# A change to a kernel

A Trainium2 kernel in raw Bass. Each change is traced through the code before it is run; then its result is given, and at the end why.

## The inputs

From the reference program:

~~~python
D_MODEL = 1024
BATCH = 1
SEQ = 256
DEPTH = 1
CTX_LEN = 256
GRID_W = 64
D_RNN = 1024
RNN_HEADS = 4
RNN_HEAD_DIM = D_RNN // RNN_HEADS
CONV_W = 4
LRU_C = 8.0
D_POOL = 1024
POOL_WINDOWS = (2, 4, 8, 16)
POOL_GROUP = D_POOL // len(POOL_WINDOWS)
IN_COLS = 2 * D_RNN + D_POOL + 2 * D_MODEL
N_EXPERTS = 32
TOP_K = 4
D_FF = 1024
SWIGLU_LIMIT = 7.0
SWIGLU_ALPHA = 1.702
EPS = 1e-6
kernel_name = 'hybrid_rglru_pool_moe_block'
_drawn_inputs = setup_inputs
def setup_inputs(seed: int = 0) -> dict:
    key = jax.random.key(seed)
    ks = iter(jax.random.split(key, 40))
    f32 = jnp.float32
    L = DEPTH
    def nrm(shape, scale):
        return jax.random.normal(next(ks), shape, f32) * scale
    def gain(shape):
        return 1.0 + 0.05 * jax.random.normal(next(ks), shape, f32)
    u = jax.random.uniform(next(ks), (L, 2, D_RNN), f32, minval=0.9, maxval=0.999)
    a0 = u ** (1.0 / LRU_C)
    lam = jnp.log(a0) - jnp.log1p(-a0)
    return {
        'x': nrm((BATCH, SEQ, D_MODEL), 1.0),
        'c': nrm((BATCH, D_MODEL), 1.0),
        'ctx': nrm((BATCH, CTX_LEN, D_MODEL), 1.0),
        'c_ctx': nrm((D_MODEL,), 1.0),
        'w_mod': nrm((L, D_MODEL, 6 * D_MODEL), 0.5 * D_MODEL ** -0.5),
        'b_mod': nrm((L, 6 * D_MODEL), 0.02),
        'norm_pre_mix': gain((L, D_MODEL)),
        'norm_post_mix': gain((L, D_MODEL)),
        'norm_pre_ffn': gain((L, D_MODEL)),
        'norm_post_ffn': gain((L, D_MODEL)),
        'w_in': nrm((L, D_MODEL, IN_COLS), D_MODEL ** -0.5),
        'conv_w': nrm((L, CONV_W, D_RNN), CONV_W ** -0.5),
        'conv_b': nrm((L, D_RNN), 0.02),
        'lru_wa': nrm((L, 2, RNN_HEADS, RNN_HEAD_DIM, RNN_HEAD_DIM), RNN_HEAD_DIM ** -0.5),
        'lru_ba': nrm((L, 2, D_RNN), 0.02),
        'lru_wx': nrm((L, 2, RNN_HEADS, RNN_HEAD_DIM, RNN_HEAD_DIM), RNN_HEAD_DIM ** -0.5),
        'lru_bx': nrm((L, 2, D_RNN), 0.02),
        'lru_lambda': lam,
        'pool_w': nrm((L, len(POOL_WINDOWS), POOL_GROUP, POOL_GROUP), POOL_GROUP ** -0.5),
        'pool_scale': 1.0 + 0.1 * jax.random.normal(next(ks), (L, D_POOL), f32),
        'w_rnn_proj': nrm((L, D_RNN, D_MODEL), D_RNN ** -0.5),
        'w_pool_proj': nrm((L, D_POOL, D_MODEL), D_POOL ** -0.5),
        'w_out': nrm((L, D_MODEL, D_MODEL), D_MODEL ** -0.5),
        'router_w': nrm((L, D_MODEL, N_EXPERTS), D_MODEL ** -0.5),
        'router_b': nrm((L, N_EXPERTS), 0.01),
        'exp_w1': nrm((L, N_EXPERTS, D_MODEL, 2 * D_FF), D_MODEL ** -0.5),
        'exp_b1': nrm((L, N_EXPERTS, 2 * D_FF), 0.02),
        'exp_w2': nrm((L, N_EXPERTS, D_FF, D_MODEL), D_FF ** -0.5),
        'exp_b2': nrm((L, N_EXPERTS, D_MODEL), 0.02),
    }
def setup_inputs(seed=0):
    import zlib
    import numpy as np
    out = dict(_drawn_inputs(seed))
    spreads = {}
    factors = {'norm_post_ffn': 4.13, 'lru_ba': 8.0, 'lru_bx': 8.0, 'exp_b1': 8.0, 'exp_b2': 8.0}
    for name, (base, spread) in spreads.items():
        noise = np.random.default_rng([zlib.crc32(name.encode()), seed]).standard_normal(out[name].shape)
        drawn = base * np.exp(spread * noise) if base else spread * noise
        out[name] = __import__('jax').numpy.asarray(drawn.astype(out[name].dtype))
    for name, factor in factors.items():
        out[name] = (out[name] * factor).astype(out[name].dtype)
    return out
~~~

## The kernel

This version passes the check below. Parts that the changes do not touch are left out, as marked.

~~~python
from contextlib import ExitStack
import numpy as np
import concourse.bass as bass
from concourse import mybir
F32 = mybir.dt.float32
BF16 = mybir.dt.bfloat16
I32 = mybir.dt.int32
U32 = mybir.dt.uint32
ALU = mybir.AluOpType
ACT = mybir.ActivationFunctionType
AX = mybir.AxisListType
ds = bass.ds
P = 128
D = 1024
KT = D // P
# ... lines 16 to 18 left out
TT = SEQ // P
# ... lines 20 to 22 left out
PAD = 8
PROW = ROW + 2 * PAD
CONV = 4
E = 32
# ... lines 27 to 33 stand in the diff
TWICE = 15
FOURS = [q for q in range(6, E - 2) if not TWICE <= q <= TWICE + 5]
NP = E + 1
FIXED = NP - 2
LAST = (E - 2) * CPI
ITEMS = NP + MORE
EPS = 1e-6
# ... lines 41 to 43 left out
CW = KT * CHUNK
BANK = 512
HALF = 512
# ... lines 47 to 68 left out
def front_plan():
    plan = [("xt", n, "V") for n in range(4)] + [("vec", 0, "V")] + [("xt", n, "A") for n in range(4, 8)]
    plan += [("xr", j, "A") for j in range(4)]
    for s in range(2 * HEADS):
        plan += [("lru", s, None), ("xr", s + 4, "A") if s < 4 else ("xp", s - 4, "A")]
    for kind in ("gg", "mr", "mp"):
        plan += [(kind, c, "A") for c in range(4)]
    plan += [("pw", g, "A") for g in range(4)]
    plan += [("rs", n, "A") for n in range(6)]
# ... lines 78 to 84 stand in the diff
    with ctx:
        def sb(name, shape, dt=F32):
            return ctx.enter_context(nc.sbuf_tensor(name, shape, dt))
        def sem(name):
            return ctx.enter_context(nc.semaphore(name))
        arena = sb("arena", [P, NSLOT * CW])
        def slot(n, w=CW):
            return arena[:, n * CW:n * CW + w]
        vtokb = sb("vtokb", [P, 2048])
        x1b = sb("x1b", [P, 2048])
        temps_at = -(-nc.sbuf_base // 32) * 32
        temps = sb("temps", [P, 4096])
        RB_at = -(-nc.sbuf_base // 32) * 32
        RB = sb("RB", [P, 1408])
        hot = sb("hot", [P, 512])
        b2buf = sb("b2buf", [P, D])
        g2row = sb("g2row", [P, D])
        psum = [ctx.enter_context(nc.psum_tensor(f"bank{b}", [P, BANK], F32)) for b in range(8)]
        ident = sb("ident", [P, P])
        ones = sb("ones", [P, P])
        upper = sb("upper", [P, P])
        slotno = sb("slotno", [P, 512])
        ecol = sb("ecol", [P, 96])
# ... lines 108 to 114 left out
        small = sb("small", [P, 160])
        lamw = sb("lamw", [P, 8 * 16])
        amod = sb("amod", [P, 2 * KT])
        stat = sb("stat", [P, 32])
# ... lines 119 to 122 left out
        rw = sb("rw", [P, KT * E])
        rb = sb("rb", [P, E])
        sh2T = sb("sh2T", [P, KT])
        tabE = sb("tabE", [1, ITEMS], I32)
        tabR = sb("tabR", [1, ITEMS], I32)
        more = sb("more", [1, 1], I32)
        rank = sb("rank", [P, TT * E])
        comb = sb("comb", [P, TT * E])
# ... lines 131 to 134 left out
        m2 = slot(M2)
        ypT = temps[:, 2048:4096].rearrange("p (j t) -> p j t", j=KT)
        mgT = m1.rearrange("p (j t) -> p j t", j=KT)
        hT = vtokb[:, :].rearrange("p (j t) -> p j t", j=KT)
# ... lines 139 to 144 stand in the diff
        modrow = [temps[:, g * 256:(g + 1) * 256] for g in range(2)]
        modw = [slot(n).rearrange("p (k n) -> p k n", k=4) for n in MOD_SLOTS]
        iotaI = nc.alloc_sbuf_tensor_at("iotaI", [P, 512], I32, offset=RB_at)
        acc = [slot(ACC), slot(ACC + 1)]
        row = {"g1": slot(ROWS_AT, D), "sc2": arena[:, ROWS_AT * CW + D:(ROWS_AT + 1) * CW], "sh2": b2buf[:, :], "g2": g2row[:, :]}
        ACC_ROWS = [("g1", "sh2"), ("sc2", "g2")]
# ... lines 151 to 156 left out
        xrp = RB[:, 0:4 * CP].rearrange("p (b s t) -> p b s t", b=2, s=2)
# ... lines 158 to 162 left out
        brow = {g: arena[:, TMP * CW + n * D:TMP * CW + (n + 1) * D] for n, g in enumerate(("g1", "sh2", "sc2", "g2"))}
        nrow = {g: arena[:, TMP * CW + (n + 4) * D:TMP * CW + (n + 5) * D] for n, g in enumerate(("g1", "sc2", "g2"))}
        wpair = [arena[:, n * CW:(n + 2) * CW] for n in PAIRS]
        w1_at = [w.rearrange("p (r n) -> p r n", r=2) for w in wpair]
        w2_at = [w.rearrange("p (r n) -> p r n", r=4) for w in wpair]
        sh2rw = RB[:, 0:KT * E].rearrange("p (k e) -> p k e", k=KT)
# ... lines 169 to 179 stand in the diff
        inc = RB[0:MORE, 864:896]
        combT = RB[0:E, 896:1152]
        posr = RB[0:MORE, 1152:1248].rearrange("p (r e) -> p r e", r=3)
        exc = RB[0:MORE, 1248:1280]
        look = RB[0:MORE, 192:384].rearrange("p (q n) -> p q n", q=2)
        tabf = RB[0:MORE, 384:386]
        turn = RB[0:MORE, 448:480]
# ... lines 187 to 193 stand in the diff
        selw = hot[:, 0:256].rearrange("p (t c) -> p t c", t=TT)
        gt = hot[:, 256:512]
        sel = gt[:, 0:128].rearrange("p (t c) -> p t c", t=TT)
        xg = temps[:, 0:512].rearrange("p (h j c) -> p h j c", h=2, j=4)
        xgt = temps[:, 512:1024]
        glu, sg, lin, yS = (vtokb[:, q * HALF:(q + 1) * HALF] for q in range(4))
        actT = sg.rearrange("p (h j c) -> p h j c", h=2, j=4)
        actf = lin
        vpart = [nc.alloc_sbuf_tensor_at(f"vpart{n}", [P, 2 * D], BF16, offset=temps_at + at)[:, :].rearrange("p (t d) -> p t d", t=TT)
# ... lines 203 to 211 left out
        xres_landed, b2_landed = sem("xres_landed"), sem("b2_landed")
# ... lines 213 to 217 left out
        modrow_ready, coef_read, wo_landed, wo_done = (
            sem(n) for n in ("modrow_ready", "coef_read", "wo_landed", "wo_done"))
# ... lines 220 to 227 left out
        g2_part, g2_summed, g2_ready, y_half = (sem(n) for n in ("g2_part", "g2_summed", "g2_ready", "y_half"))
        sh2_turned, sh2_ready, rb_summed, w_ready, gather_half = (
            sem(n) for n in ("sh2_turned", "sh2_ready", "rb_summed", "w_ready", "gather_half"))
# ... lines 231 to 235 left out
        job_done = sem("job_done")
        read_act, read_dve = sem("read_act"), sem("read_dve")
# ... lines 238 to 245 left out
        ssq2_ready, var2, root2, x1_ready, v_ready, ssq3_ready, var3, root3 = (
            sem(n) for n in ("ssq2_ready", "var2", "root2", "x1_ready", "v_ready", "ssq3_ready", "var3", "root3"))
        neg_max, exps_ready, mask_ready, comb_ready = (
            sem(n) for n in ("neg_max", "exps_ready", "mask_ready", "comb_ready"))
        table_ready, table_done, items_ready = sem("table_ready"), sem("table_done"), sem("items_ready")
        sel_ready, selw_ready, gather_done = sem("sel_ready"), sem("selw_ready"), sem("gather_done")
        glu_ready, sig_ready, act_ready = sem("glu_ready"), sem("sig_ready"), sem("act_ready")
        spread_done, gt_ready, y_ready, scatter_done = (
# ... lines 254 to 259 stand in the diff
        read_at = []
        for kind, n, reader in plan:
            if kind == "lru":
                continue
            number[kind, n] = len(read_at)
# ... lines 265 to 267 left out
        TAIL_BANK = {("rk", 0): 6, ("vt", 2): 0, ("vt", 3): 1, ("lg", 1): 7, ("rk", 1): 6}
        BANK_AFTER = {("rk", 0): ("vt", 1), ("lg", 1): ("lg", 0), ("rk", 1): ("rk", 0)}
        def bank_of(kind, n):
            return psum[TAIL_BANK.get((kind, n), 4 + number[kind, n] % 4)]
        def read_of(kind, n):
            reader, count = read_at[number[kind, n]]
            return (read_act if reader == "A" else read_dve), count
# ... lines 275 to 359 left out
        def _(sp):
            def load_expert(q, e, c):
                s = (q * CPI + c) % WSLOTS
                sp.dma_start((w1_at if c < 4 else w2_at)[s], expert_src(e, c)).then_inc(expert_landed[s], 16)
            def load_by_four(q, e, c):
# ... lines 365 to 367 left out
                elif is_double(q, c):
                    to = arena[:, (PAIRS[s] - 2) * CW:(PAIRS[s] + 2) * CW].rearrange("p (r n) -> p r n", r=4)
                    sp.dma_start(to, four_rows(e, c)).then_inc(expert_landed[s], 16)
                else:
                    r = 2 * (1 - c % 2)
                    sp.dma_start(w1_at[s], four_rows(e, c)[:, r:r + 2, :]).then_inc(expert_landed[s], 16)
            def load_last(e, c):
# ... lines 375 to 380 left out
                sp.dma_start(to[:, 0:m, :], src[:, 0:m, :]).then_inc(tail_half[c], 16)
                if c == 5:
                    sp.dma_start(to[:, 2:3, :], src[:, 2:3, :]).then_inc(tail_third, 16)
                    m = 3
                sp.dma_start(to[:, m:, :], src[:, m:, :]).then_inc(expert_landed[s], 16)
            def load_refill(e, c):
                sp.wait_ge(half_used, 1)
                sp.dma_start(w1_at[0][:, 0:1, :], expert_src(e, c)[:, 0:1, :]).then_inc(half_landed, 16)
                sp.wait_ge(w_used, 1)
                sp.dma_start(w1_at[0][:, 1:2, :], expert_src(e, c)[:, 1:2, :]).then_inc(expert_landed[0], 16)
            def load_mod(g):
                for n in range(4):
                    r = slice(n * 256, (n + 1) * 256)
                    for w in range(2):
                        o = w * D + g * HALF
                        sp.dma_start(modw[2 * (2 * g + n // 2) + w][:, n % 2 * 2:n % 2 * 2 + 2, :],
                                     w_mod[r, o:o + HALF].rearrange("(k p) n -> p k n", p=P)).then_inc(mod_landed[4 * g + n], 16)
            for t in range(4):
                src = I["ctx" if t < 2 else "x"][0, t % 2 * P:(t % 2 + 1) * P, :]
                sp.dma_start(xin[:, t, :], src).then_inc(tokens_landed[t], 16)
            load_vectors(sp, (ROWS1 + ROWS2)[1::2])
            for n, parts in enumerate(chunks):
                if n < 2:
                    load_mod(n)
                if n >= RING:
                    sp.wait_ge(*chunk_used(n - RING))
                at = RING_SLOTS[n % RING] * CW
                for src, o in parts:
# ... lines 409 to 414 left out
                    sp.dma_start(dst, src).then_inc(ring_landed[n % RING], 16)
                if n == chunk_no["pp", 2]:
                    sp.wait_ge(job_done, number["mp", 3] + 1)
                    load_expert(0, 0, 0)
                if n == chunk_no["pp", 3]:
                    sp.wait_ge(job_done, number["pw", 3] + 1)
                    load_expert(0, 0, 1)
                if n == chunk_no["rp", 0]:
                    sp.wait_ge(job_done, number["rs", 5] + 1)
                    sp.wait_ge(g2_part, 1)
                    for c in range(4):
                        sp.dma_start(wo_w[c], I["w_out"][0, c * 256:(c + 1) * 256, :].rearrange(
                            "(k p) n -> p k n", p=P)).then_inc(wo_landed, 16)
            sp.wait_ge(rows_ready, 1)
            load_expert(0, 0, 2)
            load_expert(0, 0, 3)
            sp.wait_ge(*chunk_used(chunk_no["rp", 1]))
            sp.wait_ge(*chunk_used(chunk_no["rp", 2]))
            load_expert(1, 1, 0)
            sp.wait_ge(*chunk_used(chunk_no["rp", 3]))
            load_expert(1, 1, 1)
            sp.dma_start(x1, I["x"][0].rearrange("(t p) d -> p t d", p=P)).then_inc(xres_landed, 16)
            sp.wait_ge(wo_done, 2 * TT)
# ... lines 438 to 445 stand in the diff
                    sp.wait_ge(items_ready, 1)
                e = q if q < FETCHED else sp.value_load(tabE[0:1, q + (q > TWICE):q + (q > TWICE) + 1], min_val=0, max_val=E - 1)
                for c in range(CPI):
# ... lines 449 to 451 left out
                    if n > 0 and not (c and is_double(q, c - 1)):
                        n += int(is_double(q, c))
                        sp.wait_ge(w_used, place_done(n // CPI) * CPI + n % CPI + 1)
# ... lines 455 to 460 left out
            last_item = sp.value_load(more[0:1, 0:1], min_val=0, max_val=MORE - 1) + (NP - 1)
            with sp.Fori(NP - 1, last_item + 1) as i:
                e = sp.value_load(tabE[0:1, ds(i, 1)], min_val=0, max_val=E - 1)
                for c in range(CPI):
                    sp.wait_ge(w_used, (i - 1) * CPI + (c + 1))
                    load_last(e, c)
            for t in range(TT):
                for half in range(2):
                    r = slice(half * HALF, (half + 1) * HALF)
                    sp.wait_ge(out_ready, 2 * t + half + 1)
                    sp.dma_start(out[0, t * P:(t + 1) * P, r], x1[:, t, r]).then_inc(out_written, 16)
            sp.wait_ge(out_written, 16 * 2 * TT)
        @block.gpsimd
        def _(pool):
            g = nc.gpsimd
            chain = [0]
            def link(ins):
                chain[0] += 1
                ins.then_inc(pool_chain, 1)
                pool.wait_ge(pool_chain, chain[0])
# ... lines 481 to 491 left out
            g.tensor_tensor(unit[:, :], unit[:, :], ident[:, 3 * E:4 * E], ALU.add).then_inc(unit_ready, 1)
# ... lines 493 to 506 left out
            for n in range(16):
# ... lines 508 to 510 left out
                if n >= GM_EARLY:
                    pool.wait_ge(job_done, number["gg", 0] + 1 + (n - GM_EARLY))
# ... lines 513 to 515 left out
            for g_row, c in (("g1", 2), ("sh2", 3), ("sc2", 4), ("g2", 5)):
                pool.dma_start(brow[g_row], xrows(I["b_mod"][0:1, c * D:(c + 1) * D])).then_inc(brow_landed, 16)
# ... lines 518 to 528 left out
            def bias_rows_of(e):
                g.tensor_copy(bsel[:, :], unit[:, ds(e, 1)].broadcast_to([P, SLOTS])).then_inc(bsel_ready, 1)
# ... lines 531 to 546 left out
        def _(pe):
            mm = nc.tensor.matmul
            job = [0]
            def start_job(kind, n):
                m = job[0]
                if (kind, n) in TAIL_BANK:
                    if (kind, n) in BANK_AFTER:
                        pe.wait_ge(*read_of(*BANK_AFTER[kind, n]))
                    else:
                        pe.wait_ge(v_ready, 1)
                    return bank_of(kind, n)
                if m >= 4:
                    reader, count = read_at[m - 4]
                    pe.wait_ge(read_act if reader == "A" else read_dve, count)
                return psum[4 + m % 4]
            def end_job(ins):
                job[0] += 1
                ins.then_inc(job_done, 1)
# ... lines 565 to 568 left out
            def wo(t, h, k0=0, k1=KT):
                for k in range(k0, k1):
                    last = mm(psum[2 * t + h][:, :], mgT[:, k, t * P:(t + 1) * P],
                              wo_w[k // 2][:, k % 2, h * HALF:(h + 1) * HALF], start=(k == 0), stop=(k == KT - 1))
                if k1 == KT:
                    last.then_inc(wo_done, 1)
            def fill(b, n, w=BANK):
# ... lines 576 to 584 stand in the diff
                pe.wait_ge(*read_of("vt", 0))
                bank_read(4)
                bias_products()
            def bias_products():
                for q in range(4):
                    h = q % 2
                    mm(psum[4 + q // 2][h * SLOTS:(h + 1) * SLOTS, :], bsel[:, :], b1p[:, q * HALF:(q + 1) * HALF],
                       start=True, stop=False)
            def bank_read(b):
                pe.wait_ge(*read_of(*max((key for key in number if bank_of(*key) is psum[b]), key=lambda key: number[key])))
            def mod_columns(g):
                for k in range(KT):
                    n = 2 * g + k // 4
                    if g == 0 and k == 6:
                        pe.wait_ge(consts_ready, 2)
                        fill(psum[3], 1, 256)
# ... lines 601 to 618 left out
            for kind, n, _ in plan:
# ... lines 620 to 682 left out
                elif kind in ("xp", "gg", "mr", "mp", "rp", "pp"):
                    if kind == "rp" and n == 0:
                        pe.wait_ge(yrnn_ready, 1)
                    if kind == "rp" and n == 3:
                        pe.wait_ge(gates_read, 2 * HEADS)
                        pe.wait_ge(sh2_ready, 1)
                        mm(psum[3][:, 0:E], ones[:, :], sh2sum, start=True, stop=True).then_inc(rb_summed, 1)
                    if kind == "pp" and n == 0:
                        pe.wait_ge(read_act, read_at[number["pw", 3]][1])
# ... lines 692 to 708 left out
                elif kind == "rs":
                    pe.wait_ge(gm_done, 16)
                    end_job(mm(b[:, :], ones[:, :], acc[n // 4][:, n % 4 * HALF:(n % 4 + 1) * HALF], start=True, stop=True))
                elif kind == "vt":
                    t, q = n // 2, n % 2
                    if n == 0:
# ... lines 715 to 719 left out
                        wo(0, 0, 6, KT)
                        wo(0, 1)
                        wo(1, 0)
                        pe.wait_ge(rb_summed, 2)
# ... lines 724 to 736 stand in the diff
                        wo(1, 1, 2, 6)
                        pe.wait_ge(late_landed, 16 * 2)
                    for k in range(KT):
                        if k % 4 == 0:
                            pe.wait_ge(*read_of("vt", 2 * n + k // 4))
                        last = mm(b[:, 0:E], vT[:, k, n * P:(n + 1) * P], rw[:, k * E:(k + 1) * E],
                                  start=(k == 0), stop=(k == KT - 1))
                    end_job(last)
                elif kind == "rk" and n == 0:
                    wo(1, 1, 6, KT)
# ... lines 747 to 753 stand in the diff
                    end_job(mm(b[:, 0:E], upper[:, :], mask[:, 1, :], start=False, stop=True))
                    pe.wait_ge(g2_ready, 2)
                    mm(psum[2][:, 0:E], ones[:, :], mask[:, 0, :], start=True, stop=False)
                    mm(psum[2][:, 0:E], ones[:, :], mask[:, 1, :], start=False, stop=True).then_inc(cnt_done, 1)
            def turn_weights():
                pe.wait_ge(comb_ready, 1)
                pe.wait_ge(*read_of("vt", 2))
                for t in range(TT):
# ... lines 762 to 768 stand in the diff
                    if q:
# ... lines 770 to 775 stand in the diff
            def first_turn(q):
                pe.wait_ge(xgt_ready, q + 1)
                if q:
                    bank_read(7)
                for j in range(2 * q, 2 * q + 2):
                    last = nc.tensor.transpose(psum[1 + 6 * q][:, j * P:(j + 1) * P], xgt[:, q * 256 + j % 2:q * 256 + 256:2], ident[:, :])
# ... lines 782 to 934 left out
            pe.wait_ge(*read_of("vt", 3))
# ... lines 936 to 946 left out
        def _(act):
# ... lines 948 to 950 left out
            def link(ins):
                chain[0] += 1
                ins.then_inc(act_chain, 1)
                act.wait_ge(act_chain, chain[0])
            def job_of(kind, n):
                act.wait_ge(job_done, number[kind, n] + 1)
                return bank_of(kind, n)
            act.wait_ge(consts_ready, 1)
            a.activation(small[:, 100:102], ones[:, 0:2], ACT.Sqrt)
            for t in range(4):
                act.wait_ge(tokens_landed[t], 16)
                a.activation(temps[:, 2048:3072], xin[:, t, :], ACT.Square, accum_out=stat[:, t:t + 1]).then_inc(ssq_ready, 1)
                act.wait_ge(ssq_ready, t + 1)
                if t % 2:
                    act.wait_ge(rstd_var, t // 2 + 1)
                    a.activation(stat[:, 7 + t:9 + t], stat[:, 3 + t:5 + t], ACT.Sqrt).then_inc(rstd_root, 1)
            a.activation(small[:, 102:104], ones[:, 0:2], ACT.Tanh)
            act.wait_ge(*read_of("vec", 0))
            a.activation(small[:, 0:16], vecT[:, 0:16], ACT.Tanh, scale=0.5).then_inc(silu_th, 1)
            for n in range(4, 8):
                b = job_of("xt", n)
                t, q = n // 2, n % 2
                a.activation(uT[:, 4 * q:4 * q + 4, t * P:(t + 1) * P], b[:, :].rearrange("p (j t) -> p j t", j=4),
                             ACT.Copy).then_inc(read_act, 1)
            act.wait_ge(lam_abs, 1)
            a.activation(lamw[:, 16:32], lamw[:, 0:16], ACT.Exp, scale=-1.0).then_inc(lam_exp, 1)
            for g in range(2):
                act.wait_ge(mod_ready, g + 1)
                act.wait_ge(read_act, read_at[number["xt", 7]][1])
                act.wait_ge(read_dve, read_at[number["xt", 3]][1])
# ... lines 981 to 989 left out
            act.dma_start(rb[:, :], I["router_b"].broadcast_to([P, E])).then_inc(late_landed, 16)
            act.wait_ge(consts_ready, 2)
            def take_xr(j):
# ... lines 993 to 995 left out
                a.activation(xrp[:, j % 2, :, 2:2 + CTX], b[:, :].rearrange("p (s t) -> p s t", s=2),
                             ACT.Copy).then_inc(read_act, 1)
# ... lines 998 to 1000 left out
            for s in range(2 * HEADS):
# ... lines 1002 to 1021 left out
                else:
# ... lines 1023 to 1027 left out
                    ins.then_inc(read_act, 1)
            for c in range(4):
                b = job_of("gg", c)
                a.activation(x1b[:, c * 512:(c + 1) * 512], b[:, :], ACT.Copy).then_inc(read_act, 1)
            act.wait_ge(read_act, read_at[number["gg", 3]][1])
            a.activation(x1b[:, :], x1b[:, :], ACT.Gelu_apprx_tanh).then_inc(gelu_ready, 1)
            for kind, dst in (("mr", m1), ("mp", m2)):
                if kind == "mp":
                    act.wait_ge(gm_done, GM_EARLY)
                for c in range(4):
                    b = job_of(kind, c)
                    a.activation(dst[:, c * 512:(c + 1) * 512], b[:, :], ACT.Tanh, scale=0.5).then_inc(read_act, 1)
            for gi in range(4):
                b = job_of("pw", gi)
                for j in range(2):
                    c = COL["pool_scale"] + 2 * gi + j
                    ins = a.activation(ypT[:, 2 * gi + j, :], b[:, j * SEQ:(j + 1) * SEQ], ACT.Copy,
                                       scale=vecT[:, c:c + 1])
                ins.then_inc(read_act, 1)
            for n in range(6):
                b = job_of("rs", n)
                r = row[ACC_ROWS[n // 4][n % 4 // 2]]
                a.activation(r[:, n % 2 * HALF:(n % 2 + 1) * HALF], b[:, :], ACT.Copy).then_inc(read_act, 1)
            a.activation(stat[:, 16:18], ones[:, 0:2], ACT.Sqrt).then_inc(act_warm, 1)
            act.wait_ge(act_warm, 1)
            act.wait_ge(rows_ready, 1)
            for kk in range(KT):
                act.dma_start(sh2T[:, kk:kk + 1], row["sh2"][0:1, kk * P:(kk + 1) * P]).then_inc(sh2_turned, 16)
            act.wait_ge(merged_ready, 4)
            def square_mix(t, h):
                act.wait_ge(wo_done, 2 * t + h + 1)
# ... lines 1059 to 1067 stand in the diff
                    a.activation(scratch[:, h * HALF:(h + 1) * HALF], x1[:, t, h * HALF:(h + 1) * HALF], ACT.Square,
                                 accum_out=small[:, 68 + n:69 + n]).then_inc(ssq3_ready, 1)
# ... lines 1070 to 1094 stand in the diff
                    act.wait_ge(gather_half, q + 1)
                    a.activation(xgt[:, r], psum[3 - q][:, r], ACT.Copy).then_inc(xgt_ready, 1)
                for q in range(2):
                    act.wait_ge(xT_done, q + 1)
                    a.activation(xg[:, :, 2 * q:2 * q + 2, :], psum[1 + 6 * q][:, q * 256:(q + 1) * 256].rearrange(
                        "p (j h c) -> p h j c", j=2, h=2), ACT.Copy).then_inc(xg_ready, 1)
            def take_tokens(n):
                act.wait_ge(gather_done, n)
                b = psum[6]
                a.activation(xgt, b[:, :], ACT.Copy).then_inc(xgt_ready, 1)
                act.wait_ge(xT_done, n + 2)
                b = psum[4]
                a.activation(xg, b[:, :].rearrange("p (j h c) -> p h j c", j=4, h=2), ACT.Copy).then_inc(xg_ready, 1)
            def item(i, last=False):
# ... lines 1109 to 1113 left out
                a.activation(gt, psum[5][:, 0:SEQ], ACT.Copy).then_inc(gt_ready, 1)
                if last:
                    a.activation(small[:, 40:42], ones[:, 0:2], ACT.Sqrt).then_inc(act_warm, 1)
                    for q in range(2):
                        act.wait_ge(y_half, q + 1)
                        a.activation(yS[:, q * 256:(q + 1) * 256], psum[6 + q][:, 0:256], ACT.Copy).then_inc(y_ready, 1)
                    return
                act.wait_ge(w_used, i * CPI + CPI)
# ... lines 1122 to 1128 stand in the diff
                a.activation(vpart[1][:, t, :], vtok[:, t, :], ACT.Copy).then_inc(mid_ready, 1)
            for i in range(FIXED):
                item(i)
            act.wait_ge(items_ready, 1)
# ... lines 1133 to 1136 left out
            def square_out(t, half):
# ... lines 1138 to 1141 left out
                a.activation(glu, psum[2 * t + half][:, :], ACT.Square,
                             accum_out=small[:, 32 + n:33 + n]).then_inc(ssq4_ready, 1)
                act.wait_ge(ssq4_ready, 2 * t + (1 if half else 2))
            def root_out(t):
                act.wait_ge(var4, t + 1)
                a.activation(small[:, 40 + t:41 + t], small[:, 38 + t:39 + t], ACT.Sqrt).then_inc(root4, 1)
# ... lines 1148 to 1155 left out
        def _(dve):
            v = nc.vector
            chain = [0]
            def link(ins):
                chain[0] += 1
                ins.then_inc(dve_chain, 1)
                dve.wait_ge(dve_chain, chain[0])
            def job_of(kind, n):
                dve.wait_ge(job_done, number[kind, n] + 1)
                return bank_of(kind, n)
            def col(name, n=0, w=1):
                return vecT[:, COL[name] + n:COL[name] + n + w]
            def take_turned(n):
                t, q = n // 2, n % 2
                b = job_of("xt", n)
                v.tensor_copy(uT[:, 4 * q:4 * q + 4, t * P:(t + 1) * P], b[:, :].rearrange("p (j t) -> p j t", j=4)).then_inc(read_dve, 1)
            for h in range(2):
                dve.wait_ge(ssq_ready, 2 * h + 2)
                v.tensor_scalar(stat[:, 4 + 2 * h:6 + 2 * h], stat[:, 2 * h:2 * h + 2], 1.0 / D, EPS, ALU.mult, ALU.add).then_inc(rstd_var, 1)
                dve.wait_ge(rstd_root, h + 1)
                link(v.reciprocal(stat[:, 8 + 2 * h:10 + 2 * h], stat[:, 8 + 2 * h:10 + 2 * h]))
                for t in range(2 * h, 2 * h + 2):
                    v.tensor_scalar(xin[:, t, :], xin[:, t, :], stat[:, 8 + t:9 + t], None, ALU.mult).then_inc(tok_scaled, 1)
# ... lines 1179 to 1183 left out
            v.tensor_copy(vecT[:, :], b[:, 0:NVEC]).then_inc(read_dve, 1)
# ... lines 1185 to 1196 left out
            def take_mod(g):
# ... lines 1198 to 1209 left out
                dve.wait_ge(read_act, read_at[number["xt", 7]][1])
                dve.wait_ge(read_dve, read_at[number["xt", 3]][1])
# ... lines 1212 to 1236 left out
            def conv(j):
                dve.wait_ge(read_act, read_at[number["xr", j]][1])
# ... lines 1239 to 1302 left out
            for gi in range(4):
                dve.wait_ge(read_act, read_at[number["xp", gi]][1])
# ... lines 1305 to 1328 left out
            v.tensor_tensor(g2row[:, :], acc[1][:, D:2 * D], nrow["g2"], ALU.mult)
            link(v.tensor_tensor(brow["g2"][0:1, :], brow["g2"][0:1, :], nrow["g2"][0:1, :], ALU.mult))
            v.tensor_tensor(g2row[0:1, :], g2row[0:1, :], brow["g2"][0:1, :], ALU.add).then_inc(g2_part, 1)
            dve.wait_ge(read_act, read_at[number["rs", 5]][1])
            for g in ("g1", "sh2", "sc2"):
                ins = v.tensor_tensor(row[g], row[g], brow[g], ALU.add)
            link(ins)
# ... lines 1336 to 1341 stand in the diff
                    dve.wait_ge(read_act, read_at[number["mp", 3]][1])
                b = job_of("pp", c)
                v.scalar_tensor_tensor(m2[:, r], m2[:, r], 1.0, b[:, :], ALU.add, ALU.mult).then_inc(read_dve, 1)
            dve.wait_ge(sh2_turned, 16 * KT)
            dve.wait_ge(late_landed, 16 * 2)
            sh = sh2T[:, :].rearrange("p (k e) -> p k e", e=1).broadcast_to([P, KT, E])
            link(v.tensor_tensor(sh2rw, rw[:, :].rearrange("p (k e) -> p k e", k=KT), sh, ALU.mult))
            v.tensor_reduce(sh2sum, sh2rw.rearrange("p k e -> p e k"), AX.X, ALU.add).then_inc(sh2_ready, 1)
            for c in range(4):
                r = slice(c * 512, (c + 1) * 512)
                b = job_of("rp", c)
                v.scalar_tensor_tensor(m1[:, r], m1[:, r], 1.0, b[:, :], ALU.add, ALU.mult).then_inc(read_dve, 1)
                dve.wait_ge(read_dve, read_at[number["rp", c]][1])
# ... lines 1355 to 1357 left out
            def one_hot(e, r, to=selp):
                for t in range(TT):
                    ins = v.tensor_scalar(to[:, t, :], slotno[:, ds(r * 128, SLOTS)], rank[:, ds(e + t * E, 1)], None,
                                          ALU.is_equal)
                ins.then_inc(sel_ready, 1)
            def weighted(e, r):
                for t in range(TT):
# ... lines 1365 to 1402 stand in the diff
                v.scalar_tensor_tensor(lg[:, t, :], b[:, 0:E], stat[:, 26 + t:27 + t], rb[:, :],
# ... lines 1404 to 1414 stand in the diff
                dve.wait_ge(mask_ready, t + 1)
                ins = v.scalar_tensor_tensor(rank_v[:, t, :], b[:, 0:E], 1.0, mask[:, t, :], ALU.add, ALU.mult)
# ... lines 1417 to 1442 stand in the diff
            for r in range(3):
                ins = v.tensor_scalar(ovr[:, r, :], cnt, float(SLOTS * (r + 1)), None, ALU.is_gt)
            link(ins)
            num = ecol[0:MORE, 0:E]
            link(v.tensor_tensor(turn, ovr[:, 0, :], num, ALU.mult))
            link(v.tensor_reduce(pick, turn, AX.X, ALU.max))
# ... lines 1449 to 1451 left out
            link(v.scalar_tensor_tensor(ovr[:, 0, :], num, pick, ovr[:, 0, :], ALU.not_equal, ALU.mult))
            v.tensor_scalar(turn, num, pick, back, ALU.is_equal, ALU.mult)
            v.tensor_scalar(same, num, pick, None, ALU.is_equal)
            link(v.tensor_scalar(place, num, float(TWICE), away, ALU.is_equal, ALU.mult))
# ... lines 1456 to 1469 left out
            v.tensor_reduce(tabf, look, AX.X, ALU.add).then_inc(table_ready, 1)
# ... lines 1471 to 1476 left out
            for t in range(TT):
                dve.wait_ge(high_ready, t + 1)
                v.tensor_tensor(vtok[:, t, :], vtok[:, t, :], vpart[0][:, t, :], ALU.subtract).then_inc(rest_ready, 1)
            for t in range(TT):
                dve.wait_ge(mid_ready, t + 1)
                v.tensor_tensor(vpart[2][:, t, :], vtok[:, t, :], vpart[1][:, t, :], ALU.subtract).then_inc(low_ready, 1)
# ... lines 1483 to 1537 left out
            def variance(t):
                dve.wait_ge(ssq4_ready, 2 * t + 2)
                then(v.tensor_tensor(small[:, 36 + t:37 + t], small[:, 32 + t:33 + t], small[:, 34 + t:35 + t], ALU.add))
                v.tensor_scalar(small[:, 38 + t:39 + t], small[:, 36 + t:37 + t], 1.0 / D, EPS, ALU.mult, ALU.add).then_inc(var4, 1)
# ... lines 1542 to 1548 left out
            dve.wait_ge(g2_ready, 2)
# ... lines 1550 to 1575 left out
~~~

## The check

Each version is built for the chip and then run in the instruction-level simulator with its race detector on. The run must end, and the outputs must be finite and agree with the reference within bounds. A version can fail by a data race, a semaphore race, a deadlock, NaN or inf, wrong values, a read of memory that it has not written, or a refusal by the build. The simulator fills memory that was never written with NaN and refuses most reads of bytes that still belong to an earlier tile. The race detector takes semaphore waits and drains, with what follows from them, as order. Queue order serves between TensorE's matmuls and transposes, except in the row-tile case below; on another engine it does not order a compute instruction's write after an earlier compute instruction's read, whatever the distance. It also counts as data races, when nothing orders them, two engines on one PSUM bank and 32-partition quadrant, reads included; two matmuls from different row tiles of one tiling mode into one bank and quadrant; and two Pool instructions in which different Q7 cores both read or both write the same 16 partitions, the cores being counted from each operand's start partition. A wait on an engine's compute instruction covers its earlier compute instructions. Most reads of SBUF or PSUM bytes last written under another tensor's name are refused, padding included.

## Change 1, to the kernel above

~~~diff
--- before.py
+++ after.py
@@ -27,7 +27,7 @@
 TOPK = 4
 SLOTS = 64
 MORE = 16
-FILL = (3, 1, 2)
+NEVER = 3.0e38
 CPI = 6
 SECOND_BIAS = 9
 FETCHED = 2
@@ -78,7 +78,7 @@
     plan += [("pp", c, "V") for c in range(4)]
     plan += [("rp", c, "V") for c in range(4)]
     for t in range(TT):
-        plan += [("vt", 2 * t, "A"), ("vt", 2 * t + 1, "A"), ("lg", t, "V"), ("rk", t, "V")]
+        plan += [("vt", 2 * t, "A"), ("vt", 2 * t + 1, "V" if t else "A"), ("lg", t, "V"), ("rk", t, "V")]
     return plan
 def build(nc, I, out):
     ctx = ExitStack()
@@ -139,6 +139,7 @@
         gT = x1b[:, :].rearrange("p (j t) -> p j t", j=KT)
         x1 = x1b[:, :].rearrange("p (t d) -> p t d", t=TT)
         vtok = vtokb[:, :].rearrange("p (t d) -> p t d", t=TT)
+        g1sc2 = hot[:, :]
         mG = temps[:, 2048:4096].rearrange("p (t d) -> p t d", t=TT)
         vT = temps[:, 0:2048].rearrange("p (j t) -> p j t", j=KT)
         scratch = slot(M2, D)
@@ -169,11 +170,10 @@
         sh2sum = RB[:, KT * E:KT * E + E]
         lg = RB[:, 0:64].rearrange("p (t e) -> p t e", t=TT)
         mx = RB[:, 64:80].rearrange("p (t k) -> p t k", t=TT)
-        ixf = RB[:, 80:96].rearrange("p (t k) -> p t k", t=TT)
         ew = RB[:, 96:104].rearrange("p (t k) -> p t k", t=TT)
         mask = RB[:, 128:192].rearrange("p (t e) -> p t e", t=TT)
-        oh = RB[:, 192:448].rearrange("p (t k e) -> p t k e", t=TT, k=TOPK)
-        ohw = RB[:, 448:704].rearrange("p (t k e) -> p t k e", t=TT, k=TOPK)
+        lgr = RB[:, 192:256].rearrange("p (t e) -> p t e", t=TT)
+        ex = RB[:, 256:320].rearrange("p (t e) -> p t e", t=TT)
         cnt = RB[0:MORE, 704:736]
         ovr = RB[0:MORE, 736:832].rearrange("p (r e) -> p r e", r=3)
         ovs = RB[0:MORE, 832:864]
@@ -187,7 +187,6 @@
         place = RB[0:MORE, 480:512]
         same = RB[0:MORE, 544:576]
         pick, away, back = (RB[0:MORE, 512 + n:513 + n] for n in range(3))
-        ixu = sb("ixu", [P, 16], U32)
         b2s = b2buf[0:E, :]
         rank_v = rank[:, :].rearrange("p (t e) -> p t e", t=TT)
         comb_v = comb[:, :].rearrange("p (t e) -> p t e", t=TT)
@@ -254,6 +253,7 @@
             sem(n) for n in ("spread_done", "gt_ready", "y_ready", "scatter_done"))
         ssq4_ready, var4, root4, out_ready = sem("ssq4_ready"), sem("var4"), sem("root4"), sem("out_ready")
         act_warm = sem("act_warm")
+        left_read = sem("left_read")
         act_chain, dve_chain, pool_chain, tail_chain = sem("act_chain"), sem("dve_chain"), sem("pool_chain"), sem("tail_chain")
         plan = front_plan()
         number, reads = {}, {"A": 0, "V": 0}
@@ -438,8 +438,9 @@
             load_expert(1, 1, 2)
             load_expert(0, 0, 4)
             sp.wait_ge(ssq3_ready, 2 * TT)
-            sp.wait_ge(v_ready, TT)
+            sp.wait_ge(x1_ready, 2 * TT)
             load_expert(0, 0, 5)
+            sp.wait_ge(v_ready, TT + 1)
             sp.dma_start(b2s, I["exp_b2"][0]).then_inc(b2_landed, 16)
             for q in range(1, E - 1):
                 if q == FETCHED:
@@ -576,9 +577,14 @@
                 for _ in range(n):
                     mm(b[:, 0:w], ones[:, :], slotno[:, 0:w], start=True, stop=True)
             def sum_g2(h):
-                pe.wait_ge(x1_ready, 3)
+                if h:
+                    pe.wait_ge(ssq2_ready, 2 * TT)
+                    pe.wait_ge(w_ready, 3)
+                else:
+                    pe.wait_ge(ssq2_ready, 3)
+                    pe.wait_ge(left_read, 1)
                 pe.wait_ge(g2_part, 1)
-                mm(psum[3 - h][:, :], ones[:, :], g2row[:, h * HALF:(h + 1) * HALF], start=True, stop=True).then_inc(g2_summed, 1)
+                mm(psum[2 + h][:, :], ones[:, :], g2row[:, h * HALF:(h + 1) * HALF], start=True, stop=True).then_inc(g2_summed, 1)
             def first_bias():
                 pe.wait_ge(b1_ready, 1)
                 pe.wait_ge(bsel_ready, 1)
@@ -724,13 +730,12 @@
                         wo(1, 1, 0, 2)
                     if n == 2:
                         first_bias()
-                        fill(psum[0], FILL[0])
-                    if n == 3:
                         sum_g2(0)
+                        fill(psum[0], 1, 256)
                     pe.wait_ge(w_ready, 2 * t + q + 1)
                     for j in range(4):
                         k = 4 * q + j
-                        last = nc.tensor.transpose(b[:, j * P:(j + 1) * P], mG[:, t, k * P:(k + 1) * P], ident[:, :])
+                        last = nc.tensor.transpose(b[:, j * P:(j + 1) * P], mG[:, 0, k * P:(k + 1) * P], ident[:, :])
                     end_job(last)
                 elif kind == "lg":
                     if n == 0:
@@ -747,7 +752,6 @@
                     pe.wait_ge(mask_ready, 1)
                     end_job(mm(b[:, 0:E], upper[:, :], mask[:, 0, :], start=True, stop=True))
                 elif kind == "rk":
-                    fill(b, FILL[2] - 1)
                     sum_g2(1)
                     mm(b[:, 0:E], ones[:, :], mask[:, 0, :], start=True, stop=False)
                     pe.wait_ge(mask_ready, 2)
@@ -762,7 +766,7 @@
                     last = nc.tensor.transpose(psum[0][0:E, t * P:(t + 1) * P], comb_v[:, t, :], ident[:, :])
                 last.then_inc(ct_done, 1)
             def first_gather():
-                pe.wait_ge(v_ready, TT)
+                pe.wait_ge(v_ready, 1)
                 pe.wait_ge(sel_ready, 1)
                 for q in range(2):
                     r = slice(q * 256, (q + 1) * 256)
@@ -770,6 +774,8 @@
                         pe.wait_ge(cnt_read, 1)
                     for t in range(TT):
                         for h in range(2):
+                            if t and not q:
+                                pe.wait_ge(v_ready, t + h + 1)
                             last = mm(psum[3 - q][h * SLOTS:(h + 1) * SLOTS, r], sel[:, t, :],
                                       vtok[:, t, h * HALF + q * 256:h * HALF + (q + 1) * 256], start=(t == 0), stop=(t == TT - 1))
                     last.then_inc(gather_half, 1)
@@ -1059,9 +1065,16 @@
                 a.activation(scratch[:, h * HALF:(h + 1) * HALF], psum[2 * t + h][:, :], ACT.Square, scale=0.5,
                              accum_out=small[:, 64 + 2 * t + h:65 + 2 * t + h]).then_inc(ssq2_ready, 1)
                 act.wait_ge(ssq2_ready, 2 * t + h + 1)
+            def take_turned(n):
+                t, q = n // 2, n % 2
+                b = job_of("vt", n)
+                a.activation(vT[:, 4 * q:4 * q + 4, t * P:(t + 1) * P], b[:, :].rearrange("p (j t) -> p j t", j=4),
+                             ACT.Copy).then_inc(read_act, 1)
             def roots(t):
                 act.wait_ge(var2, t + 1)
                 a.activation(stat[:, 16 + t:17 + t], stat[:, 14 + t:15 + t], ACT.Sqrt).then_inc(root2, 1)
+                if t:
+                    take_turned(2)
                 for h in range(2):
                     n = 2 * t + h
                     act.wait_ge(x1_ready, n + 1)
@@ -1070,25 +1083,21 @@
                     act.wait_ge(ssq3_ready, n + 1)
                 act.wait_ge(var3, t + 1)
                 a.activation(stat[:, 24 + t:25 + t], stat[:, 22 + t:23 + t], ACT.Sqrt).then_inc(root3, 1)
-            def take_turned(t):
-                for q in range(2):
-                    b = job_of("vt", 2 * t + q)
-                    a.activation(vT[:, 4 * q:4 * q + 4, t * P:(t + 1) * P], b[:, :].rearrange("p (j t) -> p j t", j=4),
-                                 ACT.Copy).then_inc(read_act, 1)
             square_mix(0, 0)
             square_mix(0, 1)
             roots(0)
             square_mix(1, 0)
             take_turned(0)
+            take_turned(1)
             square_mix(1, 1)
             roots(1)
-            take_turned(1)
             for t in range(TT):
                 act.wait_ge(g2_summed, t + 1)
-                a.activation(g2row[:, t * HALF:(t + 1) * HALF], psum[3 - t][:, :], ACT.Copy).then_inc(g2_ready, 1)
+                a.activation(g2row[:, t * HALF:(t + 1) * HALF], psum[2 + t][:, :], ACT.Copy).then_inc(g2_ready, 1)
                 act.wait_ge(neg_max, t + 1)
                 a.activation(ew[:, t, :], mx[:, t, 0:TOPK], ACT.Exp, bias=stat[:, 28 + t:29 + t],
-                             accum_out=stat[:, 30 + t:31 + t]).then_inc(exps_ready, 1)
+                             accum_out=stat[:, 30 + t:31 + t])
+                a.activation(ex[:, t, :], lg[:, t, :], ACT.Exp, bias=stat[:, 28 + t:29 + t]).then_inc(exps_ready, 1)
             def take_first():
                 for q in range(2):
                     r = slice(q * 256, (q + 1) * 256)
@@ -1122,7 +1131,7 @@
                 a.activation(yS, psum[6][:, :], ACT.Copy).then_inc(y_ready, 1)
             take_first()
             for t in range(TT):
-                act.wait_ge(v_ready, t + 1)
+                act.wait_ge(v_ready, 2 * t + 1)
                 a.activation(vpart[0][:, t, :], vtok[:, t, :], ACT.Copy).then_inc(high_ready, 1)
             for t in range(TT):
                 act.wait_ge(rest_ready, t + 1)
@@ -1336,6 +1345,7 @@
             v.scalar_tensor_tensor(row["g1"], row["g1"], 0.5, nrow["g1"], ALU.mult, ALU.mult)
             v.scalar_tensor_tensor(row["sc2"], row["sc2"], 1.0, nrow["sc2"], ALU.add, ALU.mult).then_inc(rows_ready, 1)
             dve.wait_ge(rows_ready, 1)
+            v.tensor_tensor(g1sc2, row["g1"][:, HALF:D], row["sc2"][:, HALF:D], ALU.mult)
             for c in range(4):
                 r = slice(c * 512, (c + 1) * 512)
                 if c == 0:
@@ -1365,38 +1375,68 @@
                     ins = v.tensor_scalar(selw[:, t, :], slotno[:, ds(r * 128, 128)], rank[:, ds(e + t * E, 1)],
                                           comb[:, ds(e + t * E, 1)], ALU.is_equal, ALU.mult)
                 ins.then_inc(selw_ready, 1)
-            ib = ecol[:, 0:E].rearrange("p (k e) -> p k e", k=1).broadcast_to([P, TOPK, E])
             def mix_half(t, h):
                 dve.wait_ge(ssq2_ready, 2 * t + h + 1)
                 r = slice(h * HALF, (h + 1) * HALF)
                 return v.tensor_tensor(mG[:, t, r], psum[2 * t + h][:, :], row["g1"][:, r], ALU.mult)
-            def tokens_of(t):
+            def root_of_mix(t):
                 dve.wait_ge(ssq2_ready, 2 * t + 2)
                 link(v.tensor_tensor(stat[:, 12 + t:13 + t], small[:, 64 + 2 * t:65 + 2 * t], small[:, 65 + 2 * t:66 + 2 * t], ALU.add))
                 v.tensor_scalar(stat[:, 14 + t:15 + t], stat[:, 12 + t:13 + t], 1.0 / D, EPS, ALU.mult, ALU.add).then_inc(var2, 1)
                 link(mix_half(t, 1))
                 dve.wait_ge(root2, t + 1)
                 link(v.reciprocal(stat[:, 18 + t:19 + t], stat[:, 16 + t:17 + t]))
+            def residual(t):
                 dve.wait_ge(xres_landed, 16)
                 for h in range(2):
                     r = slice(h * HALF, (h + 1) * HALF)
                     v.scalar_tensor_tensor(x1[:, t, r], mG[:, t, r], stat[:, 18 + t:19 + t], x1[:, t, r],
                                            ALU.mult, ALU.add).then_inc(x1_ready, 1)
+            def variance_of_sum(t):
+                dve.wait_ge(ssq3_ready, 2 * t + 2)
+                s0, s1 = (small[:, 68 + 2 * t + q:69 + 2 * t + q] for q in range(2))
+                link(v.tensor_tensor(stat[:, 20 + t:21 + t], s0, s1, ALU.add))
+                v.tensor_scalar(stat[:, 22 + t:23 + t], stat[:, 20 + t:21 + t], 1.0 / D, EPS, ALU.mult, ALU.add).then_inc(var3, 1)
+            def root_of_sum(t):
+                dve.wait_ge(root3, t + 1)
+                link(v.reciprocal(stat[:, 26 + t:27 + t], stat[:, 24 + t:25 + t]))
+            def first_tokens():
+                root_of_mix(0)
+                residual(0)
                 for h in range(2):
                     r = slice(h * HALF, (h + 1) * HALF)
-                    dve.wait_ge(x1_ready, 2 * t + h + 1)
+                    dve.wait_ge(x1_ready, h + 1)
                     if h:
-                        dve.wait_ge(ssq3_ready, 2 * t + 2)
-                        s0, s1 = (small[:, 68 + 2 * t + q:69 + 2 * t + q] for q in range(2))
-                        link(v.tensor_tensor(stat[:, 20 + t:21 + t], s0, s1, ALU.add))
-                        v.tensor_scalar(stat[:, 22 + t:23 + t], stat[:, 20 + t:21 + t], 1.0 / D, EPS, ALU.mult, ALU.add).then_inc(var3, 1)
-                    v.tensor_tensor(mG[:, t, r], x1[:, t, r], row["sc2"][:, r], ALU.mult).then_inc(w_ready, 1)
-                dve.wait_ge(root3, t + 1)
-                link(v.reciprocal(stat[:, 26 + t:27 + t], stat[:, 24 + t:25 + t]))
-                dve.wait_ge(w_ready, 2 * t + 2)
+                        variance_of_sum(0)
+                    v.tensor_tensor(mG[:, 0, r], x1[:, 0, r], row["sc2"][:, r], ALU.mult).then_inc(w_ready, 1)
+                root_of_sum(0)
+                dve.wait_ge(w_ready, 2)
                 dve.wait_ge(b1_ready, 1)
-                v.scalar_tensor_tensor(vtok[:, t, :], mG[:, t, :], stat[:, 26 + t:27 + t], row["sh2"],
-                                       ALU.mult, ALU.add).then_inc(v_ready, 1)
+                v.scalar_tensor_tensor(vtok[:, 0, :], mG[:, 0, :], stat[:, 26:27], row["sh2"], ALU.mult, ALU.add).then_inc(v_ready, 1)
+            def scaled_parts():
+                mix_half(1, 0).then_inc(left_read, 1)
+                dve.wait_ge(left_read, 1)
+                dve.wait_ge(job_done, number["vt", 1] + 1)
+                v.tensor_tensor(mG[:, 0, 0:HALF], mG[:, 1, 0:HALF], row["sc2"][:, 0:HALF], ALU.mult)
+                dve.wait_ge(xres_landed, 16)
+                v.tensor_tensor(vtok[:, 1, :], x1[:, 1, :], row["sc2"], ALU.mult)
+            def second_tokens():
+                dve.wait_ge(wo_done, 2 * TT)
+                v.tensor_tensor(mG[:, 0, HALF:D], psum[3][:, :], g1sc2, ALU.mult)
+                root_of_mix(1)
+                for h in range(2):
+                    r = slice(h * HALF, (h + 1) * HALF)
+                    v.scalar_tensor_tensor(mG[:, 0, r], mG[:, 0, r], stat[:, 19:20], vtok[:, 1, r], ALU.mult, ALU.add).then_inc(w_ready, 1)
+                residual(1)
+                take_rank(0)
+                b = job_of("vt", 3)
+                v.tensor_copy(vT[:, 4:8, P:2 * P], b[:, :].rearrange("p (j t) -> p j t", j=4)).then_inc(read_dve, 1)
+                variance_of_sum(1)
+                root_of_sum(1)
+            def second_values(h):
+                dve.wait_ge(w_ready, 2 * TT)
+                r = slice(h * HALF, (h + 1) * HALF)
+                v.scalar_tensor_tensor(vtok[:, 1, r], mG[:, 0, r], stat[:, 27:28], row["sh2"][:, r], ALU.mult, ALU.add).then_inc(v_ready, 1)
             def route(t):
                 b = job_of("lg", t)
                 dve.wait_ge(rb_summed, 2)
@@ -1404,11 +1444,10 @@
                                        ALU.mult, ALU.add).then_inc(read_dve, 1)
                 dve.wait_ge(read_dve, read_at[number["lg", t]][1])
                 link(v.max(mx[:, t, :], lg[:, t, :]))
-                link(v.max_index(ixu[:, 8 * t:8 * t + 8], mx[:, t, :], lg[:, t, :]))
-                link(v.tensor_copy(ixf[:, t, :], ixu[:, 8 * t:8 * t + 8]))
-                xb = ixf[:, t, 0:TOPK].rearrange("p (k e) -> p k e", e=1).broadcast_to([P, TOPK, E])
-                link(v.tensor_tensor(oh[:, t], ib, xb, ALU.is_equal))
-                v.tensor_reduce(mask[:, t, :], oh[:, t].rearrange("p k e -> p e k"), AX.X, ALU.add).then_inc(mask_ready, 1)
+                link(v.memset(mx[:, t, TOPK:8], NEVER))
+                link(v.match_replace(lgr[:, t, :], mx[:, t, :], lg[:, t, :], NEVER))
+                v.tensor_tensor(mask[:, t, :], lgr[:, t, :], lg[:, t, :], ALU.not_equal).then_inc(mask_ready, 1)
+            def largest(t):
                 v.tensor_scalar(stat[:, 28 + t:29 + t], mx[:, t, 0:1], -1.0, None, ALU.mult).then_inc(neg_max, 1)
             def take_rank(t):
                 b = job_of("rk", t)
@@ -1417,26 +1456,24 @@
                 ins.then_inc(read_dve, 1)
                 dve.wait_ge(*((read_dve, read_at[number["rk", t]][1])))
             mix_half(0, 0)
-            tokens_of(0)
-            mix_half(1, 0)
+            first_tokens()
+            scaled_parts()
             route(0)
-            tokens_of(1)
-            take_rank(0)
+            largest(0)
+            second_tokens()
             route(1)
+            second_values(0)
             take_rank(1)
             one_hot(0, 0, to=sel)
+            second_values(1)
+            largest(1)
             dve.wait_ge(cnt_done, 1)
             v.tensor_copy(cnt, psum[2][0:MORE, 0:E]).then_inc(cnt_read, 1)
             dve.wait_ge(exps_ready, TT)
             link(v.reciprocal(small[:, 48:50], stat[:, 30:32]))
             for t in range(TT):
-                ins = v.tensor_scalar(ew[:, t, :], ew[:, t, :], small[:, 48 + t:49 + t], None, ALU.mult)
-            link(ins)
-            for t in range(TT):
-                wb = ew[:, t, :].rearrange("p (k e) -> p k e", e=1).broadcast_to([P, TOPK, E])
-                ins = v.tensor_tensor(ohw[:, t], oh[:, t], wb, ALU.mult)
-            link(ins)
-            v.tensor_reduce(comb_v, ohw.rearrange("p t k e -> p t e k"), AX.X, ALU.add).then_inc(comb_ready, 1)
+                ins = v.scalar_tensor_tensor(comb_v[:, t, :], ex[:, t, :], small[:, 48 + t:49 + t], mask[:, t, :], ALU.mult, ALU.mult)
+            ins.then_inc(comb_ready, 1)
             dve.wait_ge(comb_ready, 1)
             weighted(0, 0)
             dve.wait_ge(cnt_read, 1)
~~~

### Trace

1. Hunks in order.
- `FILL` becomes `NEVER`; ("vt", 3) gets reader "V".
- New `g1sc2 = hot[:, :]`, `lgr` (RB 192:256), `ex` (RB 256:320), semaphore `left_read`; `ixf`, `oh`, `ohw`, `ixu` go.
- SP: `load_expert(0, 0, 5)` waits `x1_ready` 4; the `b2s` load waits `v_ready` 3.
- PE: `sum_g2(h)` writes `psum[2 + h]` under new waits; `sum_g2(0)` moves to ("vt", 2); transposes read `mG[:, 0]`; one `fill` goes, one shrinks; `first_gather` waits per half.
- ACT: `take_turned(2)` moves into `roots(1)`; g2 copies read `psum[2 + t]`; a second Exp writes `ex`.
- DVE: `tokens_of` is split; mask by `match_replace`; `comb_v` from `ex`.

2. Counts. `v_ready`: 1 after `vtok[:, 0]`, 2 and 3 after `second_values(0)` and `(1)`. SP waits 3, ACT waits 1 and 3, `first_gather` waits 1, 2, 3 (t=1: `t + h + 1`). `w_ready` reaches 4 and `x1_ready` 4. DVE increments `read_dve` in the order lg0, rk0, vt3, lg1, rk1; the plan gives lg0, rk0, vt3, lg1, rk1. ACT reads vt0, vt1, vt2, as planned. All agree.

3. Deadlock? PE ("vt", 2): `sum_g2(0)` needs `ssq2_ready` 3 (`square_mix(1, 0)`) and `left_read` 1 (`scaled_parts`); neither needs later PE work. `w_ready` 3 needs `root2` 2, which ACT gives before `take_turned(2)`. DVE runs `residual(1)` and `take_rank(0)` before `job_of("vt", 3)`, and ACT needs only `x1_ready` 3, 4 after vt2. `lg` 1 needs DVE's vt3 copy and lg0's read, both earlier. `second_values(1)` follows `one_hot`, and waits only on `w_ready` 4. No cycle.

4. Bank 2. Readers after `wo(1, 0)`: ACT `square_mix(1, 0)` and DVE `mix_half(1, 0)`, which waits `ssq2_ready` 3. `sum_g2(0)` waits on both. ACT's copy waits `g2_summed` 1; the `cnt` matmul waits `g2_ready` 2. Closed by `pe.wait_ge(left_read, 1)`.

5. Bank 3, the new read. `second_tokens` opens with `dve.wait_ge(wo_done, 2 * TT)` and at once `v.tensor_tensor(mG[:, 0, HALF:D], psum[3][:, :], g1sc2, ALU.mult)`. ACT's `square_mix(1, 1)` runs `act.wait_ge(wo_done, 4)` and then reads `psum[3][:, :]` with Square, raising `ssq2_ready` to 4. Both cover 128 partitions, so all four quadrants of bank 3. Does anything order them?
- DVE after ACT would need `ssq2_ready` 4. DVE's waits before the read: `ssq2_ready` 3, `left_read` 1, `job_done` for vt1 and lg0, `rb_summed` 2, `xres_landed`, `wo_done` 4, its own chain. The wait `dve.wait_ge(ssq2_ready, 2 * t + 2)` = 4 is inside `root_of_mix(1)`, the line after the read.
- Through PE: `wo_done` 4 comes from `wo(1, 1, 6, KT)` at ("rk", 0). ACT's square follows that increment, so nothing PE did before it can carry ACT's read.
- ACT after DVE: between `take_turned(1)` and the Square stands only the `wo_done` wait. PE's waits up to that increment cannot include DVE's read, which itself waits on it.
- The old code read bank 3 on DVE only in `mix_half(1, 1)`, behind `dve.wait_ge(ssq2_ready, 4)`; that read remains and is ordered.
The Trainium skill, "PSUM — Partial Sum Buffer", states that a ScalarE read and a VectorE read on one bank and quadrant collide; the check counts that pair as a data race. Both reads are released by the same increment, with no order between them.

6. The write side of that same instruction. `mG[:, 0, HALF:D]` was read by PE's vt1 transposes (covered by `job_done` vt1 in `scaled_parts`) and by DVE's `vtok[:, 0, :]` instruction. After the latter, `dve.wait_ge(left_read, 1)` waits on a later DVE instruction, which covers it. The same wait protects the write of `mG[:, 0, 0:HALF]`.

7. `g1sc2` is written under the name `hot` after `rows_ready` 1, with no increment; the many later `link` waits on DVE cover it before the read. `one_hot(..., to=sel)` later overwrites hot 256:384 after further links. Earlier uses of `hot` are not in the printed lines.

8. `vtok[:, 1, :]` in `scaled_parts`: written after `b1_ready` and `xres_landed` were waited. It is read after the links in `route(0)`. Its read of `x1[:, 1]` precedes `residual(1)`'s write, with links between. `second_values(h)` overwrites it after `w_ready` 4, which covers both reads. In `second_tokens` the link on `mix_half(1, 1)` covers the bank 3 product before the in-place update. Sound.

9. Bank 3's next write, `sum_g2(1)`: waits `ssq2_ready` 4 (ACT's read) and `w_ready` 3 (after both DVE reads). `first_gather` q=0 then writes bank 3 after the `cnt` matmul's `g2_ready` 2 wait. Bank 0's `fill` follows `v_ready` 1 from `start_job`; bank 1 likewise. DVE's vt3 read of bank 1 is waited by `lg` 1 on PE before `first_turn` writes it.

10. SP. `load_expert(0, 0, 5)` formerly had `v_ready` 2, covering every read of `row["sc2"]` and `row["g1"]`. The last such reads are now in `scaled_parts` and `mix_half(1, 1)`, both before `residual(1)`, so `x1_ready` 4 covers them. `b2s` overwrites `row["sh2"]` after `v_ready` 3, the last reader.

11. Routing. `memset` of `mx[:, t, 4:8]` follows a link. With 3e38 absent from `lg`, `match_replace` should alter only the top four, and `not_equal` gives four ones; the Trainium skill does not say how unmatched values are treated. `ex` = exp(lg − max) ≤ 1 is finite. RB 256:288, once `sh2sum`, is overwritten after `neg_max`, behind `rb_summed` 2. The `accum_out` Exp is covered by the next instruction's `exps_ready`. `lgr` and `ex` are overlaid later by `look`: the `comb_ready` wait orders that.

12. Values. rstd·(mix·g1·sc2) + x·sc2 equals x1·sc2 up to rounding, so the second tile's result matches the old one.

13. Weighing. Counts, waits and values hold everywhere except step 5. There ACT and DVE read bank 3 after `wo_done` 4 with no semaphore between them, on every schedule, and nothing traced earlier fails first. The unknown in step 11 is only a possibility. The forecast is a PSUM bank conflict reported as a data race at the first instruction of `second_tokens`.

Verdict before the run: it fails with a data race (chance of passing: 5 in 100).

### Result

The version failed with a data race.

~~~text
PsumBankConflict: PSUM bank conflict (core 0): Activation READ(bank3) and the earlier DVE READ(bank3) both use PSUM bank 3, partitions 0-31, and nothing orders them: the earlier instruction is DVE instruction #266 and engine Activation is only synchronized with DVE instructions through #254.
Prior Instruction I-7336 : DVE TensorTensor wait:S[wo_done]>=4 out=[dt.float32@temps_set+2560:[[4096, 128], [1, 512]]] in=[dt.float32@bank3_set:[[512, 128], [1, 512]], dt.float32@hot_set:[[512, 128], [1, 512]]] op=AluOpType.mult 
Current Instruction I-6399 : ACT Activation wait:S[wo_done]>=4 out=[dt.float32@arena_set+33280:[[36864, 128], [1, 512]], dt.float32@small_set+67:[[160, 128], [1, 1]]] in=[dt.float32@bank3_set:[[512, 128], [1, 512]], 0, 0.5, 0] func=ActivationFunctionType.Square  update:S[ssq2_ready]++1
~~~

## Trying a fix

Step 5 found this fault. The message's earlier DVE #266, I-7336, is the product of `psum[3]` with `g1sc2`; Activation I-6399 is the Square of `square_mix(1, 1)`. Both wait `wo_done` 4, and Activation is synchronized with DVE only through #254. The product must wait for `ssq2_ready` 4.

~~~diff
--- before.py
+++ after.py
@@ -1422,5 +1422,5 @@
                 v.tensor_tensor(vtok[:, 1, :], x1[:, 1, :], row["sc2"], ALU.mult)
             def second_tokens():
-                dve.wait_ge(wo_done, 2 * TT)
+                dve.wait_ge(ssq2_ready, 2 * TT)
                 v.tensor_tensor(mG[:, 0, HALF:D], psum[3][:, :], g1sc2, ALU.mult)
                 root_of_mix(1)
~~~

`ssq2_ready` 4 is raised by the Square that reads bank 3, itself after `wo_done` 4, so the DVE product follows both the matmuls and ACT's read. No cycle arises: before that Square, ACT needs nothing of `second_tokens`, and PE issues `wo(1, 1, 6, KT)` without it. No count changes. The remaining risk is a hidden second fault, in `match_replace`, the reuse of `hot` or a left-out line; passing is more likely than not. Chance of passing: 77 in 100.

The patched version passed the check.

The run confirms that replacing the opening wait of `second_tokens`, `wo_done` 4, by `ssq2_ready` 4 removes the conflict; `match_replace` and `hot` show no second fault in this run, and the patched version was not run on a chip. The patch cures the fault. It gives up the overlap of the early product with ACT's Square. The product could equally stand after the same wait inside `root_of_mix(1)` (not run). The try's "must" is stricter than the rule: an order the other way, ACT's Square after the product, would also separate the two reads (not run).

## Why change 1 failed

The deciding rule comes from the check and the message: two engines on one bank and quadrant need an order, reads included. The Trainium skill, "PSUM — Partial Sum Buffer", measures two colliding readers as an error with status 1004 and mostly wrong data. The same would be expected of this version on a chip when the two reads overlap (not run). Before the change, DVE's read waited on the semaphore that ACT's Square raises.

The trace in hindsight. Step 5 decided it and named the pair in the message. Step 13 expected the report at the product; the message raises it at ACT's Square and names the product as the earlier access.

Step 3 is false in "ACT needs only `x1_ready` 3, 4 after vt2": `roots(1)` also waits `var3` 2, which DVE gives after its vt3 copy, and `ssq3_ready` 3 and 4, which ACT raises itself. No cycle follows.

At least three statements rested on left-out lines. Step 5's "only in `mix_half(1, 1)`" leaves aside the likely unprinted reader of the `rb_summed` sum in `psum[3]`. Step 7 could not see earlier uses of `hot`. Step 10 assumed which bytes `load_expert(0, 0, 5)` overwrites.

Step 11's doubt over `match_replace` is answered for the simulator: the patched version keeps those lines and its outputs agree with the reference. The trace named no second fault, and the run of the patched version showed none.

To carry over. When a change adds or hoists an access to a PSUM bank, list the other engines' accesses to that bank on the same 32-partition quadrants, reads included, and check that semaphore waits, direct or through another engine, order each pair. Two readers that wait only on the same matmul increment are not ordered with each other.
